# A change to a kernel

A Trainium2 kernel in raw Bass. Each change is traced through the code before it is run; then its result is given, and at the end why.

## The inputs

From the reference program:

~~~python
D_MODEL = 1024
BATCH = 1
SEQ = 1024
DEPTH = 1
DEC_BATCH = 8
DEC_SEQ = 1
PAST_LEN = 1024
PAGE_SIZE = 128
HEAD_DIM = 64
N_HEADS = 8
N_KV_HEADS = 2
GQA_GROUP = N_HEADS // N_KV_HEADS
WINDOW = 128
D_ATTN = N_HEADS * HEAD_DIM
D_KV = N_KV_HEADS * HEAD_DIM
D_LRU = 256
N_LRU_BLOCKS = 4
LRU_BLOCK = D_LRU // N_LRU_BLOCKS
LRU_CONV = 4
LRU_C = 8.0
D_SC = 256
SC_CONV = 3
D_MIX = D_ATTN + D_LRU + D_SC
D_IN = D_ATTN + 2 * D_KV + 2 * D_LRU + 3 * D_SC
D_FF = 2816
FFN_CONV = 3
EPS = 1e-6
kernel_name = "hymba_style_swa_rglru_shortconv_decoder_step"
_drawn_inputs = setup_inputs
def setup_inputs(seed: int = 0) -> dict:
    key = jax.random.key(seed)
    ks = jax.random.split(key, 32)
    nrm = jax.random.normal
    f32 = jnp.float32
    win = min(WINDOW, PAST_LEN)
    u = jax.random.uniform(ks[20], (DEPTH, D_LRU), f32, 0.9, 0.999)
    s = u ** (1.0 / LRU_C)
    lam = jnp.log(s) - jnp.log1p(-s)
    return {
        "x_prompt": nrm(ks[0], (BATCH, SEQ, D_MODEL), f32),
        "x_sample": nrm(ks[1], (DEC_BATCH, DEC_SEQ, D_MODEL), f32),
        "cache_k": nrm(ks[2], (DEPTH, DEC_BATCH, win, N_KV_HEADS, HEAD_DIM), f32),
        "cache_v": nrm(ks[3], (DEPTH, DEC_BATCH, win, N_KV_HEADS, HEAD_DIM), f32),
        "state_rglru": 0.5 * nrm(ks[4], (DEPTH, DEC_BATCH, D_LRU), f32),
        "state_lru_conv": 0.5 * nrm(ks[5], (DEPTH, DEC_BATCH, LRU_CONV - 1, D_LRU), f32),
        "state_sconv": 0.5 * nrm(ks[6], (DEPTH, DEC_BATCH, SC_CONV - 1, D_SC), f32),
        "state_ffn_conv": 0.5 * nrm(ks[7], (DEPTH, DEC_BATCH, FFN_CONV - 1, 2 * D_FF), f32),
        "g_mix": 1.0 + 0.02 * nrm(ks[8], (DEPTH, D_MODEL), f32),
        "w_in": nrm(ks[9], (DEPTH, D_MODEL, D_IN), f32) * D_MODEL ** -0.5,
        "sinks": 0.5 * nrm(ks[10], (DEPTH, N_HEADS), f32),
        "lru_conv_w": nrm(ks[11], (DEPTH, LRU_CONV, D_LRU), f32) * LRU_CONV ** -0.5,
        "lru_conv_b": 0.01 * nrm(ks[12], (DEPTH, D_LRU), f32),
        "lru_wa": nrm(ks[13], (DEPTH, N_LRU_BLOCKS, LRU_BLOCK, LRU_BLOCK), f32) * LRU_BLOCK ** -0.5,
        "lru_ba": 0.01 * nrm(ks[14], (DEPTH, D_LRU), f32),
        "lru_wi": nrm(ks[15], (DEPTH, N_LRU_BLOCKS, LRU_BLOCK, LRU_BLOCK), f32) * LRU_BLOCK ** -0.5,
        "lru_bi": 0.01 * nrm(ks[16], (DEPTH, D_LRU), f32),
        "lru_lambda": lam,
        "sc_conv_w": nrm(ks[17], (DEPTH, SC_CONV, D_SC), f32) * SC_CONV ** -0.5,
        "g_out": 1.0 + 0.02 * nrm(ks[18], (DEPTH, D_MIX), f32),
        "w_out": nrm(ks[19], (DEPTH, D_MIX, D_MODEL), f32) * D_MIX ** -0.5,
        "g_ffn": 1.0 + 0.02 * nrm(ks[21], (DEPTH, D_MODEL), f32),
        "w_up": nrm(ks[22], (DEPTH, D_MODEL, 2 * D_FF), f32) * D_MODEL ** -0.5,
        "ffn_conv_w": nrm(ks[23], (DEPTH, FFN_CONV, 2 * D_FF), f32) * FFN_CONV ** -0.5,
        "w_down": nrm(ks[24], (DEPTH, D_FF, D_MODEL), f32) * D_FF ** -0.5,
        "g_final": 1.0 + 0.02 * nrm(ks[25], (D_MODEL,), f32),
    }
def setup_inputs(seed=0):
    import zlib
    import numpy as np
    out = dict(_drawn_inputs(seed))
    spreads = {}
    factors = {'sinks': 8.0,
     'lru_ba': 8.0,
     'lru_bi': 8.0,
     'g_out': 29.919,
     'g_final': 21.907,
     'g_ffn': 7.19}
    for name, (base, spread) in spreads.items():
        noise = np.random.default_rng([zlib.crc32(name.encode()), seed]).standard_normal(out[name].shape)
        drawn = base * np.exp(spread * noise) if base else spread * noise
        out[name] = __import__('jax').numpy.asarray(drawn.astype(out[name].dtype))
    for name, factor in factors.items():
        out[name] = (out[name] * factor).astype(out[name].dtype)
    return out
~~~

## The kernel

This version passes the check below. Parts that the changes do not touch are left out, as marked.

~~~python
from contextlib import ExitStack
import numpy as np
import concourse.bass as bass
from concourse import mybir
F32 = mybir.dt.float32
F32R = mybir.dt.float32r
ALU = mybir.AluOpType
ACT = mybir.ActivationFunctionType
P = 128
D = 1024
KD = D // P
SEQ = 1024
NS = 8
T = SEQ + NS
NT = 3
TW = T // NT
# ... lines 17 to 19 left out
HG = 4
# ... lines 21 to 65 left out
    after, order = {}, []
# ... lines 67 to 93 left out
SIDE = [name for name, _ in ORDER if name[0] == "sample" or name in (("norm", "A", 0), ("norm", "C", 0), ("norm", "A", 1))]
MAIN = [name for name, _ in ORDER if name not in SIDE]
SQ_STEPS = (("x", 0), ("x", 1), ("x", 2), ("B", 0), ("A", 0), ("C", 0), ("A", 1), ("C", 1), ("A", 2), ("C", 2))
# ... lines 97 to 191 left out
def mid_banks(tp, t):
    return MID_BANKS[(3 * (tp - MID_PAIRS[0]) + mid_tiles(tp).index(t)) % 3]
# ... lines 194 to 219 left out
def halves_of(split):
    kind, n, x = split
    if kind == "S":
        return (S_PARTS.index(x),)
# ... lines 224 to 239 left out
def bank_free():
    last, free = {}, {}
    for key in phases(t_reads, lambda u: [("S", u, b) for b in range(3)]):
        kind, n, i = key[0], key[1], key[-1]
        b = S_BANKS[n % 2][i] if kind == "S" else mid_banks(n, key[2])[i] if kind == "M" else T_BANKS[n][i]
        free[key] = last.get(b, 0)
# ... lines 246 to 248 left out
def square_n(u, p):
    return 4 * (u - LAST_S[0]) + ("p2", "p7", "p3", "p4").index(p)
# ... lines 251 to 288 left out
def build(nc, dram, outs):
    ctx = ExitStack()
    with ctx:
        def sb(name, shape, dt=F32):
            return ctx.enter_context(nc.sbuf_tensor(name, shape, dt))
        def sem(name):
            return ctx.enter_context(nc.semaphore(name))
        x_sb = sb("x_sb", [P, KD, T])
        h_hi = sb("h_hi", [P, KD, T], F32R)
        h_lo = sb("h_lo", [P, KD, T], F32R)
        raw = [sb(f"raw{r}", [P, KD * P]) for r in range(RAW)]
        w_hi = [sb(f"w_hi{r}", [P, KD * P], F32R) for r in range(SPLIT)]
        w_lo = [sb(f"w_lo{r}", [P, KD * P], F32R) for r in range(SPLIT)]
        act_hi = [sb(f"act_hi{r}", [P, T], F32R) for r in range(2)]
        act_lo = [sb(f"act_lo{r}", [P, T], F32R) for r in range(2)]
        split_hi = w_hi + [a[:, 0:KD * P] for a in act_hi]
        split_lo = w_lo + [a[:, 0:KD * P] for a in act_lo]
        zb_base = nc.sbuf_base
        zb = sb("zb", [P, 11, T])
        hx_hi = nc.alloc_sbuf_tensor_at("hx_hi", [P, 3 * HALF, TW], F32R, offset=zb_base)
        hx_lo = nc.alloc_sbuf_tensor_at("hx_lo", [P, 3 * HALF, TW], F32R, offset=zb_base + 3 * HALF * TW * 4)
        q_sb = zb[:, 0:HG, :]
        k_sb = zb[:, 4, :]
        v_tok = zb[:, 5, 0:SEQ].rearrange("p (n d) -> p n d", n=NB)
        b_out = [zb[:, 6 + c, :] for c in range(2)]
# ... lines 314 to 320 stand in the diff
        sq_x = [sq] + [zb_flat[:, o:o + KD * TW].rearrange("p (k t) -> p k t", k=KD) for o in (0, 5 * T)]
# ... lines 322 to 327 stand in the diff
        const = sb("const", [P, n_const])
        at = [0]
        def cut(n):
            at[0] += n
            return const[:, at[0] - n:at[0]]
        gain_mix, gain_out, gain_ffn, gain_fin = (cut(KD) for _ in range(4))
        sinks = cut(8)
        sink_pairs = sinks.rearrange("p (g q c) -> p q g c", g=G, q=2)
        lru_cw = cut(8).rearrange("p (c k) -> p c k", c=2)
        lru_cb, lru_ba, lru_bi, lru_lam = (cut(2) for _ in range(4))
        sc_cw = cut(6).rearrange("p (c k) -> p c k", c=2)
        lru_st = cut(48).rearrange("p (c b k) -> p c b k", c=2, b=NS)
        h0 = cut(16).rearrange("p (c b) -> p c b", c=2)
        sc_st = cut(32).rearrange("p (c b k) -> p c b k", c=2, b=NS)
        sink_s = cut(2)
# ... lines 343 to 349 stand in the diff
        small = sb("small", [P, 64])
        neg_max = [small[:, 4 * b:4 * b + 4] for b in range(2)]
        maxes = [small[:, 8 + 4 * b:12 + 4 * b] for b in range(2)]
        sink_exp = [small[:, 16 + 4 * b:20 + 4 * b] for b in range(2)]
        sums = [small[:, 24 + 4 * b:28 + 4 * b] for b in range(2)]
        c8 = small[:, 32:34]
# ... lines 356 to 358 left out
        h_stage = sb("h_stage", [P, 2, NS + 1])
        lru_stage = sb("lru_stage", [P, 2, 3 + 3 * NS])
        sc_stage = sb("sc_stage", [P, 2, 2 + 2 * NS])
# ... lines 362 to 371 left out
        sq_a01 = gates[:, 0:HG * TW].rearrange("p (k t) -> p k t", k=HG)
        sq_c0 = gates[:, HG * TW:6 * TW].rearrange("p (k t) -> p k t", k=2)
# ... lines 374 to 393 left out
        s_q_own = xc[:, 520:520 + NS * 36].rearrange("p (b r) -> p b r", b=NS)[:, :, 0:HG]
# ... lines 395 to 397 left out
        pad_u = sb("pad_u", [P, PADC])[:, :]
# ... lines 399 to 440 left out
        score_ps = psum[:, 3 * 512:5 * 512].rearrange("p (c k) -> p c k", c=HG)
# ... lines 442 to 468 left out
        sq_ready, sq_sum_ready = sem("sq_ready"), sem("sq_sum_ready")
        consts_made = sem("consts_made")
# ... lines 471 to 488 left out
        def tile(t):
            return slice(t * TW, (t + 1) * TW)
# ... lines 491 to 516 left out
        def f32(ap):
            return ap.bitcast(F32)
# ... lines 519 to 525 left out
        def _(sp):
            w_dram = dram["w"]
            def load_slot(s):
# ... lines 529 to 533 left out
                elif u == RAW:
                    sp.wait_ge(task_done, done_at(("norm", "C", 2)))
# ... lines 536 to 554 left out
            def store_pair(j):
                if j in MIXED:
                    sp.wait_ge(pair_ready, MIXED.index(j) + 1)
# ... lines 558 to 620 left out
            for s in range(OUT_SLOT0, FFN_SLOT0 + RAW + 1):
# ... lines 622 to 626 left out
                if s == OUT_SLOT0 + 3:
                    sp.wait_ge(task_done, done_at(("norm", "A", 1)))
# ... lines 629 to 673 left out
            for q in range(12, len(LOADS)):
# ... lines 675 to 682 left out
                more = {("S", 0): (1, 1), ("S", 1): (1, 1), ("S", 2): (2, 2), ("S", 3): (1, 2), ("T", 4): (2, 2), ("T", 5): (2, 1),
                        ("T", 6): (2, 2), ("T", 7): (1, 3), ("S", 8): (1, 1), ("S", 9): (1, 1)}.get((kind, u), (0, 0))[c]
# ... lines 685 to 701 left out
            for m in range(HALF):
                sp.wait_ge(x2_back[m], 16)
            sp.wait_ge(x2_last_back, 32)
            sp.wait_ge(act_stored, 32 * NG)
            sp.wait_ge(kv_stored, 16 * 2)
            sp.wait_ge(stored, 16 * (7 + 4 * NT))
# ... lines 708 to 714 stand in the diff
                                    base=0, pattern=[[-1, P]], channel_multiplier=1).then_inc(consts_made, 1)
            link(nc.gpsimd.memset(half[:, :], 1.0))
            link(nc.gpsimd.affine_select(out=half[:, 0:1], in_=half[:, 0:1], compare_op=ALU.is_gt, fill=0.0,
                                         base=HD, pattern=[[0, 1]], channel_multiplier=-1))
            nc.gpsimd.affine_select(out=half[:, 1:2], in_=half[:, 1:2], compare_op=ALU.is_ge, fill=0.0,
                                    base=-HD, pattern=[[0, 1]], channel_multiplier=1).then_inc(consts_made, 1)
            def samples(pad):
                return pad[:, SEQ + 2:SEQ + 2 + 3 * NS].rearrange("p (b k) -> p b k", b=NS)
            def lo(s):
                pool.wait_ge(w_hi_ready, split_at(s))
                nc.gpsimd.tensor_tensor(split_lo[split_of(s)][:, :], raw_view[raw_of(s)],
                                        f32(split_hi[split_of(s)][:, :]), ALU.subtract).then_inc(w_lo_ready, 1)
# ... lines 727 to 729 left out
            pool.wait_ge(sq_ready, NT)
# ... lines 731 to 733 left out
            nc.gpsimd.affine_select(out=mask[:, WIN:], in_=mask[:, WIN:], compare_op=ALU.is_ge, fill=MASKED,
                                    base=0, pattern=[[-1, WIN]], channel_multiplier=1).then_inc(consts_made, 1)
# ... lines 736 to 761 left out
        def _(act):
            link = Link(act, a_link)
            def hi(s):
                act.wait_ge(raw_landed[raw_of(s)], landed_at(s))
                before = split_before(s)
                if before is not None:
                    act.wait_ge(job_done, last_job(before) + 1)
                nc.scalar.activation(split_hi[split_of(s)][:, :], raw_view[raw_of(s)], ACT.Copy).then_inc(w_hi_ready, 1)
            def square(src, dst):
                nc.scalar.activation(dst, src, ACT.Square).then_inc(sq_ready, 1)
# ... lines 772 to 776 left out
            act.wait_ge(consts_made, 2)
# ... lines 778 to 781 left out
            for t in range(NT):
# ... lines 783 to 794 left out
                if t == 1:
                    nc.scalar.activation(sq_x[0], x_sb[:, :, tile(0)], ACT.Square).then_inc(sq_ready, 1)
                    hi(2)
            root(("norm", "x", 0), rstd[:, tile(0)], D)
            for t in range(1, NT):
                nc.scalar.activation(sq_x[t], x_sb[:, :, tile(t)], ACT.Square).then_inc(sq_ready, 1)
# ... lines 801 to 864 left out
            def square_a(t):
                act.wait_ge(att_ready, (6, 12, UNITS)[t])
                if t:
                    act.wait_ge(task_done, done_at(("norm", "A", t - 1)))
# ... lines 869 to 871 left out
            def square_c(t):
                act.wait_ge(job_read, SB_JOB0 + 2 * t + 2)
                if t:
                    act.wait_ge(task_done, done_at(("pv", UNITS - 1)))
                    act.wait_ge(task_done, done_at(("norm", "C", t - 1)))
# ... lines 877 to 894 left out
            def x_part_hi(name):
                act.wait_ge(x_part_made, X_MADE.index(name) + 1)
# ... lines 897 to 905 left out
            def part(n, name):
                if n == 0 or n == 1 and name in SUMS:
                    act.wait_ge(job_done, last_job(split_before(FFN_SLOT0 + PART_HOME.index(name) // 2)) + 1)
# ... lines 909 to 985 left out
            def read_v1(n):
# ... lines 987 to 989 left out
                nc.scalar.activation(v1, bank["A"], ACT.Copy).then_inc(read_by_act, 1)
            def read_c11(n):
                act.wait_ge(product_done, product_at(n, "p2"))
                act.wait_ge(conv_done, 2 * n)
                nc.scalar.activation(pad_g[:, 2:2 + TW], bank["A"], ACT.Copy).then_inc(read_by_act, 1)
# ... lines 995 to 1030 left out
            def s_hi(u, part):
                act.wait_ge(down_done, HOME_FREE["S", u, part])
                if part in SUMS:
                    act.wait_ge(down_sum_ready, len(SUMS) * unit_rank(u) + SUMS.index(part) + 1)
# ... lines 1035 to 1040 left out
            def item_hi(n):
# ... lines 1042 to 1053 left out
                else:
                    act.wait_ge(down_done, DONE_N["M", MID_PAIRS[-1], {"b21": 0, "D3": 0, "b22": 1, "D4": 1}.get(name, 2), 1])
# ... lines 1056 to 1269 left out
            last_square(6)
            last_square(7)
            last_gain(6)
            fin_root(2)
            last_gain(7)
        @block.vector
# ... lines 1276 to 1287 stand in the diff
            def w_lo_ffn(s):
                dve.wait_ge(w_hi_ready, split_at(s))
                V.tensor_tensor(split_lo[split_of(s)][:, :], raw_view[raw_of(s)], f32(split_hi[split_of(s)][:, :]),
                                ALU.subtract).then_inc(w_lo_ready, 1)
            def samples(pad, k):
                return pad[:, SEQ + k - 1:SEQ + k - 1 + k * NS].rearrange("p (b k) -> p b k", b=NS)
            def x_split(t, ks):
                for k in ks:
                    dve.wait_ge(h_hi_ready, KD * t + k + 1)
                    V.scalar_tensor_tensor(out=h_lo[:, k, tile(t)], in0=x_sb[:, k, tile(t)],
                                           scalar=gain_mix[:, k:k + 1], in1=f32(h_hi[:, k, tile(t)]),
                                           op0=ALU.mult, op1=ALU.subtract).then_inc(h_ready, 1)
            def evac(j, dst, sample_dst=None):
# ... lines 1301 to 1304 left out
                if sample_dst is None or t < NT - 1:
# ... lines 1306 to 1313 left out
            V.tensor_tensor(w_lo[0][:, h0_], raw[0][:, h0_], f32(w_hi[0][:, h0_]), ALU.subtract).then_inc(w0_lo_half, 1)
            x_split(0, range(2))
            dve.wait_ge(w_hi_ready, 1)
            V.tensor_tensor(w_lo[0][:, h1_], raw[0][:, h1_], f32(w_hi[0][:, h1_]), ALU.subtract).then_inc(w_lo_ready, 1)
# ... lines 1318 to 1320 left out
            sq_tree("x", 0, KD, sq_x[0])
            x_split(2, range(KD))
            reciprocal(("norm", "x", 0), rstd[:, tile(0)])
            sq_tree("x", 1, KD, sq_x[1])
            evac(0, k_sb)
            sq_tree("x", 2, KD, sq_x[2])
# ... lines 1327 to 1337 left out
            def lru_constants():
                dve.wait_ge(lam_ready, 2)
                link(V.tensor_scalar(lam_t[:, 0:2], lru_lam, -1.0, 0.0, ALU.mult, ALU.max))
                link(V.tensor_tensor(c8, lam_t[:, 0:2], lam_t[:, 2:4], ALU.add))
                link(V.tensor_scalar(c8, c8, C_LRU, None, ALU.mult))
                V.tensor_scalar(neg_c8, c8, -1.0, None, ALU.mult).then_inc(c8_ready, 2)
            def conv_lru(c, part):
                s = samples(x_pad, 4)
                if part:
                    link(V.scalar_tensor_tensor(out=conv_t, in0=x_pad[:, 2:2 + XC], scalar=lru_cw[:, c, 2:3],
                                                in1=conv_t, op0=ALU.mult, op1=ALU.add))
                    V.scalar_tensor_tensor(out=xc[:, 0:SEQ], in0=x_pad[:, 3:3 + SEQ], scalar=lru_cw[:, c, 3:4],
                                           in1=conv_t[:, 0:SEQ], op0=ALU.mult, op1=ALU.add)
                    V.scalar_tensor_tensor(out=xc[:, SEQ:], in0=s[:, :, 3], scalar=lru_cw[:, c, 3:4],
                                           in1=conv_t[:, SEQ + 3:XC:4], op0=ALU.mult, op1=ALU.add).then_inc(xc_ready, 1)
# ... lines 1353 to 1356 left out
                link(V.tensor_scalar(conv_t, x_pad[:, 0:XC], lru_cw[:, c, 0:1], lru_cb[:, c:c + 1], ALU.mult, ALU.add))
                link(V.scalar_tensor_tensor(out=conv_t, in0=x_pad[:, 1:1 + XC], scalar=lru_cw[:, c, 1:2],
                                            in1=conv_t, op0=ALU.mult, op1=ALU.add))
# ... lines 1360 to 1362 left out
            def lru_root(c):
                dve.wait_ge(decay_ready, c + 1)
                link(V.tensor_tensor(b_out[c], r_a, r_a, ALU.mult))
                V.scalar_tensor_tensor(out=conv_t[:, 0:T], in0=b_out[c], scalar=1.0, in1=conv_t[:, 0:T],
                                       op0=ALU.add, op1=ALU.mult).then_inc(bx_ready, 1)
            def lru_scan(c):
                dve.wait_ge(root_done, c + 1)
                link(V.tensor_tensor(i_g, i_g, conv_t[:, 0:T], ALU.mult))
                V.tensor_tensor_scan(b_out[c][:, 0:SEQ], r_a[:, 0:SEQ], i_g[:, 0:SEQ], 0.0, ALU.mult, ALU.add)
                link(V.tensor_tensor(b_out[c][:, SEQ:], r_a[:, SEQ:], h0[:, c, :], ALU.mult))
                link(V.tensor_tensor(b_out[c][:, SEQ:], b_out[c][:, SEQ:], i_g[:, SEQ:], ALU.add))
# ... lines 1374 to 1376 left out
            def conv3(pad, w, tmp, out):
                link(V.tensor_scalar(tmp, pad[:, 0:YC], w(0), None, ALU.mult))
                link(V.scalar_tensor_tensor(out=tmp, in0=pad[:, 1:1 + YC], scalar=w(1), in1=tmp,
                                            op0=ALU.mult, op1=ALU.add))
                V.scalar_tensor_tensor(out=out[:, 0:SEQ], in0=pad[:, 2:2 + SEQ], scalar=w(2), in1=tmp[:, 0:SEQ],
                                       op0=ALU.mult, op1=ALU.add)
                return V.scalar_tensor_tensor(out=out[:, SEQ:], in0=samples(pad, 3)[:, :, 2], scalar=w(2),
                                              in1=tmp[:, SEQ + 2:YC:3], op0=ALU.mult, op1=ALU.add)
# ... lines 1385 to 1394 left out
            def sc_conv(c, part):
                tmp, out, w = conv_t[:, 0:YC], y_c[c], lambda k: sc_cw[:, c, k:k + 1]
                if part == 0:
# ... lines 1398 to 1402 left out
                    link(V.scalar_tensor_tensor(out=tmp, in0=pad3[:, 1:1 + YC], scalar=w(1), in1=tmp,
                                                op0=ALU.mult, op1=ALU.add))
                if part == 1:
                    if c:
                        dve.wait_ge(kv_stored, 16 * 2)
                    V.scalar_tensor_tensor(out=out[:, 0:SEQ], in0=pad3[:, 2:2 + SEQ], scalar=w(2), in1=tmp[:, 0:SEQ],
                                           op0=ALU.mult, op1=ALU.add)
                    link(V.scalar_tensor_tensor(out=out[:, SEQ:], in0=samples(pad3, 3)[:, :, 2], scalar=w(2),
                                                in1=tmp[:, SEQ + 2:YC:3], op0=ALU.mult, op1=ALU.add))
# ... lines 1412 to 1415 left out
            def score_max(u):
                b, half_, low = u % 2, u % 2, WIN if u < G else 0
                dve.wait_ge(scores_done, u + 1)
                if u == 0:
                    dve.wait_ge(consts_made, 5)
                if u >= 2:
                    dve.wait_ge(trans_done, u - 1)
                for c in range(HG):
                    h = c // 2 * HG + 2 * half_ + c % 2
                    ins = V.tensor_tensor_reduce(probs[b][:, c, low:], score_ps[:, c, low:], mask[:, low:], SCALE,
                                                 sinks[:, h:h + 1], ALU.add, ALU.max, maxes[b][:, c:c + 1])
# ... lines 1427 to 1429 left out
                V.tensor_tensor(sink_exp[b].rearrange("p (g c) -> p g c", g=G), sink_pairs[:, half_, :, :],
                                neg_max[b].rearrange("p (g c) -> p g c", g=G), ALU.add).then_inc(neg_max_ready, 1)
            def rescale(u):
                b, low = u % 2, WIN if u < G else 0
                dve.wait_ge(exp_done, u + 1)
                link(V.tensor_tensor(sums[b], sums[b], sink_exp[b], ALU.add))
                link(V.reciprocal(sums[b], sums[b]))
                for c in range(HG):
# ... lines 1438 to 1446 left out
            def bc(ap):
                return ap.unsqueeze(2).broadcast_to([ap.shape[0], NS, HG])
            def sample_task(k):
# ... lines 1450 to 1452 left out
                if k == 0:
# ... lines 1454 to 1460 left out
                    V.tensor_tensor(s_esink, sink_s[0:32, :], s_nmax, ALU.add).then_inc(s_neg_ready, 1)
                if k == 1:
                    dve.wait_ge(s_exp_done, 1)
                    link(V.tensor_tensor(s_sum, s_sum, s_esink, ALU.add))
# ... lines 1465 to 1476 left out
                if k == 3:
                    V.tensor_tensor(q_s, side_ps[:, 0:32].rearrange("p (b c) -> p b c", b=NS),
                                    s_bc.rearrange("p (b c) -> p b c", b=NS), ALU.add).then_inc(read_v, 1)
            for j in range(len(FIRST_JOBS), FILL_JOB0):
                s, t = z_job(j)
                if 28 <= j < 30:
                    reciprocal(("norm", "B", j - 28), rstd_b[:, tile(j - 28)])
# ... lines 1484 to 1489 left out
                elif s in LG_SLOTS:
                    evac(j, g_in[LG_SLOTS.index(s)])
# ... lines 1492 to 1502 left out
                    lru_root((j - 13) // 10)
                if j in (14, 24):
                    lru_scan((j - 14) // 10)
                if j in (20, 21):
                    n = j - 20
                    dve.wait_ge(task_done, done_at(("v", n)))
# ... lines 1509 to 1516 stand in the diff
                for c in range(2):
                    ins = V.scalar_tensor_tensor(out=b_out[c], in0=b_out[c], scalar=gain_out[:, 4 + c:5 + c], in1=rstd_b,
                                                 op0=ALU.mult, op1=ALU.mult)
                ins.then_inc(b_scaled, 1)
            def a_scale(t):
                for k in range(HG):
# ... lines 1523 to 1525 left out
            def fill_evac(n):
                j = FILL_JOB0 + n
                s, t = z_job(j)
                if s in SC_SLOTS:
                    evac(j, c_out[SC_SLOTS.index(s)])
                else:
                    c = SU_SLOTS.index(s)
# ... lines 1533 to 1548 left out
            def ab_lo(t, k0, k1):
                dve.wait_ge(h_hi_ready, X_SPLITS + 2 * t + 1)
                for k in range(k0, k1):
                    ins = V.tensor_tensor(h_lo[:, k, tile(t)], zb[:, (k if k < 4 else k + 2), tile(t)],
                                          f32(h_hi[:, k, tile(t)]), ALU.subtract)
# ... lines 1554 to 1561 left out
            def c_lo(t):
                dve.wait_ge(cm_ready, t + 1)
                dve.wait_ge(h_hi_ready, X_SPLITS + 2 * t + 2)
                for k in range(2):
                    ins = V.tensor_tensor(h_lo[:, 6 + k, tile(t)], c_out[k][:, tile(t)],
                                          f32(h_hi[:, 6 + k, tile(t)]), ALU.subtract)
                ins.then_inc(h_ready, 1)
            def x2_add(j):
# ... lines 1570 to 1575 left out
                V.tensor_tensor(x2_sum[t], x2_sum[t], x2_sq[i % 2], ALU.add).then_inc(x2_added, 1)
# ... lines 1577 to 1583 left out
            def x_diff(name, a, b, op):
                dve.wait_ge(x_part_made, X_MADE.index(name))
                V.tensor_tensor(x_f[name], x_f[a], x_f[b], op).then_inc(x_part_made, 1)
            def x_part_lo(name):
                dve.wait_ge(x_hi_ready, X_PARTS.index(name) + 1)
                V.tensor_tensor(x_lo[name], x_f[name], f32(x_hi[name]), ALU.subtract).then_inc(x_ready, 1)
            def out_evac(j):
# ... lines 1591 to 1593 left out
                V.tensor_tensor(x_sb[:, m, tile(t)], job_ps[(OUT_JOB0 + j) % 3], x_sb[:, m, tile(t)],
                                ALU.add).then_inc(job_read, 1)
            def raw_part(n, name):
                block, half_ = divmod(("a11", "a12", "a21", "a22").index(name), 2)
                return raw_view[raw_of(FFN_SLOT0 + 2 * n + block)][:, half_ * HALF * P:(half_ + 1) * HALF * P]
            def part_rest(n, name):
                dve.wait_ge(part_hi_ready, part_at(n, name))
                whole = part_sum[SUMS.index(name)] if name in SUMS else raw_part(n, name)
                V.tensor_tensor(part_lo[name], whole, f32(part_hi[name]), ALU.subtract).then_inc(part_lo_ready, 1)
            for i in range(UNITS):
# ... lines 1604 to 1606 left out
                if i == 0:
                    reciprocal(("norm", "B", NT - 1), rstd_b[:, tile(NT - 1)])
# ... lines 1609 to 1614 left out
                if i == 8:
                    sq_tree("A", 0, HG, sq_a01)
                if i == 10:
                    reciprocal(("norm", "A", 0), rstd_a[0])
# ... lines 1619 to 1624 left out
                if i == 13:
                    sq_tree("C", 0, 2, sq_c0)
                    ab_lo(0, 0, 6)
                if i == 14:
                    reciprocal(("norm", "C", 0), rstd_c[0])
# ... lines 1630 to 1643 left out
            sq_tree("A", 1, HG, sq_a01)
            w_lo_ffn(OUT_SLOT0 + 1)
            for o in range(NT * KD):
                if o == 0:
                    w_lo_ffn(OUT_SLOT0 + 2)
                elif o in SPLIT_OUT:
                    w_lo_ffn(OUT_SLOT0 + SPLIT_OUT[o])
                for j in SQ_AT.get(o, ()):
                    x2_add(j)
                if o == 17:
                    x_norm(1, "b12")
# ... lines 1655 to 1661 stand in the diff
                if o == 0:
                    reciprocal(("norm", "A", 1), rstd_a[1])
                    w_lo_ffn(OUT_SLOT0 + 3)
# ... lines 1665 to 1675 stand in the diff
                if o == 6:
                    c_lo(1)
                if o == 7:
                    reciprocal(("norm", "A", 2), rstd_a[2])
                if o == 8:
                    a_scale(2)
                if o == 9:
                    reciprocal(("norm", "C", 2), rstd_c[2])
# ... lines 1684 to 1704 left out
                if o == 19:
                    x_diff("D1", "b11", "b12", ALU.subtract)
                if o == 20:
                    x_diff("D3", "b12", "b22", ALU.subtract)
                    x_diff("D2", "b22", "D1", ALU.add)
# ... lines 1710 to 1712 left out
            def part_add(n, name):
# ... lines 1714 to 1719 left out
                right = part_sum[SUMS.index(b)] if b in SUMS else raw_part(n, b)
                V.tensor_tensor(part_sum[SUMS.index(name)], raw_part(n, a), right, ALU.add).then_inc(part_sum_ready, 1)
            def read_v2(n):
                dve.wait_ge(product_done, product_at(n, "p6"))
                dve.wait_ge(read_by_act, act_read(n, "V1"))
                V.tensor_tensor(v2, v1, bank["B"], ALU.subtract).then_inc(read_by_dve, 1)
            def read_v3(n):
                dve.wait_ge(product_done, product_at(n, "p7"))
                V.tensor_tensor(v3, bank["B"], v1, ALU.subtract).then_inc(read_by_dve, 1)
            def read_c22(n):
                dve.wait_ge(product_done, product_at(n, "p5"))
                dve.wait_ge(read_by_dve, dve_read(n, "V3"))
                V.tensor_tensor(pad_u[:, 2 + TW:2 + 2 * TW], v3, bank["C"], ALU.subtract).then_inc(read_by_dve, 1)
            def read_c21(n):
                dve.wait_ge(product_done, product_at(n, "p4"))
                V.tensor_tensor(pad_u[:, 2:2 + TW], bank["B"], v1, ALU.subtract).then_inc(read_by_dve, 1)
            def read_c12(n):
                dve.wait_ge(product_done, product_at(n, "p3"))
                dve.wait_ge(read_by_dve, dve_read(n, "V2"))
                V.tensor_tensor(pad_g[:, 2 + TW:2 + 2 * TW], bank["C"], v2, ALU.add).then_inc(read_by_dve, 1)
            def tap_1(n, c):
                dve.wait_ge(tap_done, 2 * n + (2, 1)[c])
                pad, tmp, k = (pad_g, pad_u)[c], (tmp_g, tmp_u)[c], 3 * (2 * n + c) + 1
                link(V.scalar_tensor_tensor(out=tmp, in0=pad[:, 1:1 + YC], scalar=ffn_cw[:, k:k + 1], in1=tmp,
                                            op0=ALU.mult, op1=ALU.add))
            def tap_2(n, c):
                pad, tmp, y, k = (pad_g, pad_u)[c], (tmp_g, tmp_u)[c], (y_g, y_u)[c], 3 * (2 * n + c) + 2
                V.scalar_tensor_tensor(out=y[:, 0:SEQ], in0=pad[:, 2:2 + SEQ], scalar=ffn_cw[:, k:k + 1], in1=tmp[:, 0:SEQ],
                                       op0=ALU.mult, op1=ALU.add)
                V.scalar_tensor_tensor(out=y[:, SEQ:], in0=samples(pad, 3)[:, :, 2], scalar=ffn_cw[:, k:k + 1],
                                       in1=tmp[:, SEQ + 2:YC:3], op0=ALU.mult, op1=ALU.add).then_inc(conv_done, 1)
# ... lines 1751 to 1755 left out
            def pair_diffs(j):
                f0, f1 = act_f
                dve.wait_ge(act_ready, 2 * j + 2)
                link(V.tensor_tensor(act_diff[:, tile(0)], f0[:, tile(0)], f0[:, tile(1)], ALU.subtract))
                V.tensor_tensor(f0[:, tile(1)], f0[:, tile(1)], f1[:, tile(1)], ALU.subtract)
                link(V.tensor_tensor(act_diff[:, tile(1)], f1[:, tile(1)], act_diff[:, tile(0)], ALU.add))
                V.tensor_tensor(act_diff[:, tile(2)], f1[:, tile(0)], act_diff[:, tile(1)], ALU.subtract).then_inc(pair_ready, 1)
            def t_lo(tp, c):
                e, s, n = t_entry(tp, c), down_slot("T", tp, c), 2 * chunks_of("T", tp) * P
                dve.wait_ge(down_hi, SPLIT_N["T", tp, c])
                V.tensor_tensor(split_lo[e][:, 0:n], raw_view[raw_of(s)][:, 0:n], f32(split_hi[e][:, 0:n]), ALU.subtract).then_inc(down_lo, 1)
            def s_lo(u, part):
                dve.wait_ge(down_hi, SPLIT_N["S", u, part])
                hi_, lo_ = unit_home(split_hi, u, part), unit_home(split_lo, u, part)
                if part in SUMS:
                    V.tensor_tensor(lo_, unit_sum(u, part), f32(hi_), ALU.subtract).then_inc(down_lo, 1)
                else:
                    V.tensor_tensor(by_chunk(lo_), unit_block(u, part), by_chunk(f32(hi_)), ALU.subtract).then_inc(down_lo, 1)
            def unit_sums(u):
# ... lines 1775 to 1782 left out
                for k, (name, a, b) in enumerate((("S1", "a21", "a22"), ("S2", "a11", "S1"), ("S3", "a11", "a21"), ("S4", "a12", "S2"))):
                    if b in SUMS:
                        dve.wait_ge(down_sum_ready, n + SUMS.index(b) + 1)
                    right = by_chunk(unit_sum(u, b)) if b in SUMS else unit_block(u, b)
                    V.tensor_tensor(by_chunk(unit_sum(u, name)), unit_block(u, a), right, ALU.add).then_inc(down_sum_ready, 1)
            def item_lo(n):
                item = X_ITEMS[n]
                dve.wait_ge(act_hi_ready, n + 1)
                V.tensor_tensor(item_home(y_lo, item), item_stage(item), f32(item_home(y_hi, item)), ALU.subtract).then_inc(act_split, 1)
            def s_read(u, p):
# ... lines 1793 to 1800 left out
                V.tensor_tensor(y, y, src, ALU.subtract if p in ("p5", "p6") else ALU.add).then_inc(down_read, 1)
            def t_read(tp, i):
# ... lines 1803 to 1806 left out
                V.tensor_tensor(y, y, down_ps[T_BANKS[tp][i]], ALU.add).then_inc(down_read, 1)
            def join_x2(m):
                dve.wait_ge(x2_last_back, 32)
                y = x_sb[:, m, tile(2)]
                V.tensor_tensor(y, y, x2_stage[m // HALF][:, m % HALF, :], ALU.add).then_inc(x2_joined, 1)
            def mid_read(tp, t):
                for i in range(2):
# ... lines 1814 to 1818 left out
                    V.tensor_tensor(y, y, down_ps[mid_banks(tp, t)[i]], ALU.add).then_inc(down_read, 1)
            def mid_add(u, p):
# ... lines 1821 to 1823 left out
                total = total_sq[s_output(u, p)[1]]
# ... lines 1825 to 1827 left out
                V.tensor_tensor(total, total, square_ps[k % 2], ALU.add).then_inc(fin_added, 1)
            def last_add(m):
# ... lines 1830 to 1834 left out
                V.tensor_tensor(last_sq[g], last_sq[g], last_tmp[k % 2], ALU.add).then_inc(last_added, 1)
# ... lines 1836 to 1839 left out
            def fin_scale(t, m, ready):
                V.tensor_tensor(x_sb[:, m:m + 2, tile(t)], x_sb[:, m:m + 2, tile(t)],
                                rstd[:, tile(t)].unsqueeze(1).broadcast_to([P, 2, TW]), ALU.mult).then_inc(ready, 1)
# ... lines 1843 to 2091 left out
        def _(pe):
            mm = nc.tensor.matmul
            def passes(out, chunks):
                n = 3 * len(chunks)
                at = 0
                for wh, wl, xh, xl in chunks:
                    for a, b in ((wh, xh), (wh, xl), (wl, xh)):
                        ins = mm(out, a, b, start=(at == 0), stop=(at == n - 1))
# ... lines 2100 to 2110 left out
            def first_job(f, slot0, ready):
# ... lines 2112 to 2118 left out
                for k in range(KD):
# ... lines 2120 to 2124 left out
                    for a, b in ((wh, h_hi), (wh, h_lo), (wl, h_hi)):
                        ins = mm(first_ps[f], a, b[:, k, tile(t)], start=(at == 0), stop=(at == 3 * KD - 1))
                        at += 1
                return ins
            def gates(c, w):
# ... lines 2130 to 2132 left out
                for t in range(NT):
# ... lines 2134 to 2139 left out
                    mm(gate_ps[t], gate_w[:, col:col + P], xc[:, tile(t)], start=True, stop=True).then_inc(gates_done, 1)
            def fill(i, lo, hi):
                for chunk in range(FILLS * i + lo, FILLS * i + hi):
# ... lines 2143 to 2150 left out
                    mm(out, wh, h_hi[:, k, tile(t)], start=(k == 0), stop=False)
                    mm(out, wh, h_lo[:, k, tile(t)], start=False, stop=False)
                    ins = mm(out, wl, h_hi[:, k, tile(t)], start=False, stop=(k == KD - 1))
                    if k == KD - 1:
                        ins.then_inc(job_done, 1)
            def task(name):
                same = SIDE if name in SIDE else MAIN
                n = same.index(name)
                if n:
# ... lines 2160 to 2162 left out
                    pe.wait_ge(read_a if ORDER[TASK[before]][1] == "A" else read_v, read_at(before))
                out_ps = side_ps if name in SIDE else task_ps
                kind = name[0]
                if kind == "norm":
                    _, which, t = name
                    if which == "X":
                        pe.wait_ge(x2_added, (KD - 1) * (t + 1))
# ... lines 2170 to 2178 stand in the diff
                        ins = nc.tensor.transpose(task_ps[:, b * P:(b + 1) * P], vT[:, n * WIN:(n + 1) * WIN], ident[:, :])
                if kind == "pv":
                    u = name[1]
                    n = u // 2
                    pe.wait_ge(probs_t_ready, u + 1)
                    blocks = [1] if n == 0 else [0, 1]
                    for b in blocks:
                        for g in range(G):
                            ins = mm(task_ps[g * HD:(g + 1) * HD, 0:2 * WIN], v_tok[:, n - 1 + b, g * HD:(g + 1) * HD],
# ... lines 2188 to 2192 left out
            def sample(k):
                if k == 0:
                    pe.wait_ge(s_ready, 1)
                    pe.wait_ge(cache_landed, 32)
                    pe.wait_ge(read_a, read_at(("norm", "B", NT - 1)))
                    for b in range(NS):
                        for g in range(G):
                            rows = slice(g * HD, (g + 1) * HD)
                            mm((side_ps, task_ps)[g][0:32, 0:WIN], s_q[rows, b, :], ck[rows, b, :], start=(b == 0), stop=(b == NS - 1))
                    return mm(side_ps[0:32, WIN:WIN + 2], s_qk, half[:, :], start=True, stop=True)
                if k == 2:
# ... lines 2204 to 2206 left out
                    for g in range(G):
                        ins = mm(side_ps[g * HD:(g + 1) * HD, 64:96], ones[0:32, 0:HD], s_diag[:, g, :], start=True, stop=True)
                    return ins
                for b in range(NS):
                    for g in range(G):
                        o = b * HG
                        ins = mm(side_ps[g * HD:(g + 1) * HD, o:o + HG], cv[:, b, g * HD:(g + 1) * HD],
                                 s_pt[:, g * 32 + o:g * 32 + o + HG], start=True, stop=True)
                return ins
            def scores(u):
# ... lines 2217 to 2220 left out
                for c in range(2):
                    for g in range(G):
                        rows = slice(g * HD, (g + 1) * HD)
                        ins = mm(score_ps[:, 2 * g + c, low:], q_sb[rows, 2 * half_ + c, n * WIN:(n + 1) * WIN],
                                 k_sb[rows, (n - 1) * WIN + low:(n + 1) * WIN], start=True, stop=True)
                ins.then_inc(scores_done, 1)
            def transposes(u):
# ... lines 2228 to 2230 left out
                for s in ([1] if u < G else [0, 1]):
                    for c in range(HG):
# ... lines 2233 to 2235 left out
            pe.wait_ge(consts_made, 4)
            for j in range(FILL_JOB0):
# ... lines 2238 to 2241 left out
                if j in (10, 11, 19, 20):
                    gates(j // 16, (10, 11, 19, 20).index(j) % 2)
                if j == 20:
                    pe.wait_ge(job_read, NT * (V_SLOT + 1))
                for name in AFTER.get(j, []):
                    task(name)
            for i in range(UNITS):
# ... lines 2249 to 2252 left out
                early = AFTER.get(("early", i), [])
# ... lines 2254 to 2259 left out
                for name in AFTER.get(("step", i), []):
# ... lines 2261 to 2263 left out
                for name in AFTER.get(("late", i), []):
                    task(name)
            for j in range(NT * KD):
# ... lines 2267 to 2271 left out
                if j == 2:
                    pe.wait_ge(read_a, read_at(("norm", "A", 1)))
# ... lines 2274 to 2278 left out
                for k in range(KD):
# ... lines 2280 to 2283 left out
                    for a, b in ((wh, xh), (wh, xl), (wl, xh)):
                        ins = mm(out, a, b, start=(at == 0), stop=(at == 3 * KD - 1))
                        at += 1
                ins.then_inc(job_done, 1)
                for name in AFTER.get(J, []):
# ... lines 2289 to 2291 left out
            def first_product(name):
                *pairs, to = FIRST_PRODUCTS[name]
                for c, (part, x) in enumerate(pairs):
                    pe.wait_ge(part_lo_ready, part_at(0, part))
                    pe.wait_ge(x_ready, X_PARTS.index(x) + 1)
# ... lines 2297 to 2509 left out
~~~

## The check

Each version is built for the chip and then run in the instruction-level simulator with its race detector on. The run must end, and the outputs must be finite and agree with the reference within bounds. A version can fail by a data race, a semaphore race, a deadlock, NaN or inf, wrong values, a read of memory that it has not written, or a refusal by the build. The simulator fills memory that was never written with NaN and refuses most reads of bytes that still belong to an earlier tile.

## Change 1, to the kernel above

~~~diff
--- before.py
+++ after.py
@@ -314,7 +314,9 @@
         c_out = [zb[:, 8 + c, :] for c in range(2)]
         rstd = zb[:, 10, :]
         zb_flat = zb[:, :, :].rearrange("p k t -> p (k t)")
+        att_base = nc.sbuf_base
         att = sb("att", [P, 9 * TW])
+        att_r = nc.alloc_sbuf_tensor_at("att_r", [P, 9 * TW], F32R, offset=att_base)
         probs = [att[:, b * 1024:(b + 1) * 1024].rearrange("p (c k) -> p c k", c=HG) for b in range(2)]
         probs_t = att[:, 2048:3072].rearrange("p (s q) -> p s q", s=2)
         sq = att[:, 0:KD * TW].rearrange("p (k t) -> p k t", k=KD)
@@ -322,6 +324,9 @@
         sq_b = att[:, 0:2 * T].rearrange("p (c t) -> p c t", c=2)
         sq_a = att[:, 0:HG * TW].rearrange("p (k t) -> p k t", k=HG)
         sq_c = att[:, HG * TW:6 * TW].rearrange("p (k t) -> p k t", k=2)
+        sq_b_r = att_r[:, 0:2 * T].rearrange("p (c t) -> p c t", c=2)
+        sq_a_r = att_r[:, 0:2 * TW].rearrange("p (k t) -> p k t", k=2)
+        sq_c_r = att_r[:, HG * TW:6 * TW].rearrange("p (k t) -> p k t", k=2)
         x2_sum = [att[:, o * TW:(o + 1) * TW] for o in (6, 0, 1)]
         x2_sq = [att[:, (7 + b) * TW:(8 + b) * TW] for b in range(2)]
         n_const = 4 * KD + 8 + 2 * (4 + 1 + 1 + 1 + 1 + 3) + 2 * 8 * (3 + 1 + 2) + 2 + 2 * NF * 3
@@ -343,7 +348,8 @@
         ffn_cw = cut(2 * NF * 3)
         ffn_st = sb("ffn_st", [P, 2 * NF * 16])
         ffn_tail = sb("ffn_tail", [P, 2 * NF * 2])
-        ones = sb("ones", [P, P])
+        ones_r = sb("ones_r", [P, P], F32R)
+        ones = ones_r[:, :].bitcast(F32)
         ident = sb("ident", [P, P])
         half = sb("half", [P, 2])
         eps = sb("eps", [P, 1])
@@ -708,7 +714,8 @@
         @block.gpsimd
         def _(pool):
             link = Link(pool, p_link)
-            nc.gpsimd.memset(ones[:, :], 1.0).then_inc(consts_made, 1)
+            link(nc.gpsimd.memset(half[:, :], 1.0))
+            nc.gpsimd.tensor_copy(ones_r[:, :], half[:, 0:1].broadcast_to([P, P])).then_inc(consts_made, 1)
             nc.gpsimd.memset(eps[:, :], EPS).then_inc(consts_made, 1)
             link(nc.gpsimd.memset(ident[:, :], 0.0))
             nc.gpsimd.affine_select(out=ident[:, :], in_=ident[:, :], compare_op=ALU.not_equal, fill=1.0,
@@ -1276,12 +1283,17 @@
         def _(dve):
             V = nc.vector
             link = Link(dve, v_link)
-            def sq_tree(which, t, n, sq):
+            def sq_tree(which, t, n, sq, parts=None):
                 dve.wait_ge(sq_ready, SQ_STEPS.index((which, t)) + 1)
                 while n > 2:
                     n //= 2
                     link(V.tensor_tensor(sq[:, 0:n, :], sq[:, 0:n, :], sq[:, n:2 * n, :], ALU.add))
-                V.tensor_tensor(sq[:, 0, :], sq[:, 0, :], sq[:, 1, :], ALU.add).then_inc(sq_sum_ready, 1)
+                if parts is None:
+                    V.tensor_tensor(sq[:, 0, :], sq[:, 0, :], sq[:, 1, :], ALU.add).then_inc(sq_sum_ready, 1)
+                    return
+                link(V.tensor_tensor(sq[:, 0, :], sq[:, 0, :], sq[:, 1, :], ALU.add))
+                link(V.tensor_copy(parts[:, 1, :], sq[:, 0, :]))
+                V.tensor_tensor(parts[:, 0, :], sq[:, 0, :], f32(parts[:, 1, :]), ALU.subtract).then_inc(sq_sum_ready, 1)
             def reciprocal(name, dst):
                 dve.wait_ge(read_a, read_at(name))
                 link(V.reciprocal(dst, dst))
@@ -1509,8 +1521,7 @@
                     V.tensor_copy(v_tok[:, 4 * n:4 * n + 4, :],
                                   task_ps[:, :].rearrange("p (n d) -> p n d", n=4)).then_inc(read_v, 1)
                 if j == 25:
-                    dve.wait_ge(sq_ready, SQ_STEPS.index(("B", 0)) + 1)
-                    V.tensor_tensor(sq_b[:, 0, :], sq_b[:, 0, :], sq_b[:, 1, :], ALU.add).then_inc(sq_sum_ready, 1)
+                    sq_tree("B", 0, 2, sq_b, sq_b_r)
                 if j in LO_AT:
                     w_lo_ffn(LO_AT[j])
             def b_scale():
@@ -1655,7 +1666,7 @@
                 if o == 18:
                     x_part_lo("b12")
                 if o == 2:
-                    sq_tree("C", 1, 2, sq_c)
+                    sq_tree("C", 1, 2, sq_c, sq_c_r)
                 out_evac(o)
                 if o < 2:
                     att_evac(UNITS - 2 + o)
@@ -1665,11 +1676,11 @@
                 if o == 1:
                     a_scale(1)
                 if o == 4:
-                    sq_tree("C", 2, 2, sq_c)
+                    sq_tree("C", 2, 2, sq_c, sq_c_r)
                 if o in (3, 4):
                     ab_lo(1, 3 * (o - 3), 3 * (o - 2))
                 if o == 3:
-                    sq_tree("A", 2, HG, sq_a)
+                    sq_tree("A", 2, HG, sq_a, sq_a_r)
                 if o == 4:
                     reciprocal(("norm", "C", 1), rstd_c[1])
                     c_scale(1)
@@ -2170,9 +2181,14 @@
                         total = x2_sum[t]
                     else:
                         pe.wait_ge(sq_sum_ready, SQ_STEPS.index((which, 0 if which == "B" else t)) + 1)
-                        total = {"x": sq_x[t][:, 0, :], "B": sq_b[:, 0, tile(t)], "A": (sq_a if t > 1 else sq_a01)[:, 0, :],
-                                 "C": (sq_c if t else sq_c0)[:, 0, :]}[which]
-                    ins = mm(out_ps[:, 0:TW], ones[:, :], total, start=True, stop=True)
+                        total = {"x": sq_x[t][:, 0, :], "B": None, "A": sq_a01[:, 0, :], "C": sq_c0[:, 0, :]}[which]
+                    parts = {("B", 0): sq_b_r[:, :, tile(0)], ("B", 1): sq_b_r[:, :, tile(1)], ("B", 2): sq_b_r[:, :, tile(2)],
+                             ("A", 2): sq_a_r, ("C", 1): sq_c_r, ("C", 2): sq_c_r}.get((which, t))
+                    if parts is not None:
+                        mm(out_ps[:, 0:TW], ones_r[:, :], parts[:, 1, :], start=True, stop=False)
+                        ins = mm(out_ps[:, 0:TW], ones_r[:, :], parts[:, 0, :], start=False, stop=True)
+                    else:
+                        ins = mm(out_ps[:, 0:TW], ones[:, :], total, start=True, stop=True)
                 if kind == "v":
                     for b in range(4):
                         n = 4 * name[1] + b
~~~

### Trace

1. The hunks, in order.
- Hunk 1: `att_r`, an F32R tensor of `[P, 9*TW]` placed at `att_base`, the same bytes as `att`.
- Hunk 2: views `sq_b_r`, `sq_a_r`, `sq_c_r` of `att_r`.
- Hunk 3: `ones` becomes an F32 bitcast of a new F32R tensor `ones_r`.
- Hunk 4: Pool fills `ones_r` by a linked memset of `half` and a broadcast `tensor_copy`; `consts_made` is touched.
- Hunk 5: `sq_tree` gains `parts`: sum, copy to `parts[:,1]`, remainder to `parts[:,0]`; `sq_sum_ready`, `v_link`.
- Hunk 6: the B sum at `j == 25` goes through `sq_tree`.
- Hunks 7 and 8: ("C",1), ("C",2), ("A",2) pass their `_r` views.
- Hunk 9: PE issues two accumulating F32R matmuls into `out_ps[:, 0:TW]` for B0 to B2, A2, C1, C2.

2. Shapes. T = 1032, TW = 344, `att` has 3096 elements per partition. `sq_b_r` covers 0:2064, `sq_a_r` 0:688, `sq_c_r` 1376:2064. Each lies inside 3096 and inside the range of its F32 twin (`sq_a` 0:1376). `att_base = nc.sbuf_base` is read just before `sb("att", ...)`, so the offset matches provided `sb` adds no padding; `att_r` takes no new space, and `ones_r` has the size of `ones`.

3. Semaphore counts. `consts_made` is raised once by the old memset and once by the new copy, so the waits for 2, 4 and 5 keep their meaning. `sq_tree` raises `sq_sum_ready` once on either branch. For B, n = 2 skips the `while`, the wait is `SQ_STEPS.index(("B",0)) + 1` = 4 as in the removed line, and one increment follows. PE still waits for 4 (B), 8 (C1), 9 (A2), 10 (C2). No wait left with the removed block.

4. Values in `sq_tree`, for C1. `sq[:,0]` (1376:1720) receives the sum. The copy writes the F32R-rounded sum to `parts[:,1]` (1720:2064), over the second addend, which the linked add has already read. The subtraction reads `sq[:,0]` and `f32(parts[:,1])` and writes `parts[:,0]`, the same bytes as `sq[:,0]`, element for element. Both earlier instructions are wrapped in `link`, so the read-after-write pairs are ordered as far as `Link` waits after each; its body is left out. For A2, n = 4 halves once (0:688 += 688:1376), then the same three steps run on 0:344 and 344:688. High part plus remainder restores the sum.

5. Do reads under one name meet bytes written under the other? The subtraction reads `sq[:,0]` under `att`, last written under `att` by the add. It reads `parts[:,1]` under `att_r`, written by the copy. PE reads both halves under `att_r`, both written under that name before `sq_sum_ready` rises. After PE, `att` bytes 0:2064 belong to `att_r`, so the next reads under `att` need a fresh write. C2: ACT's `square_c(2)` rewrites the squares after `task_done` for ("norm","C",1). `probs[b][:, c, low:]` is written by `score_max` before use; with low = WIN for u < G, columns 0:WIN stay unwritten, and `transposes` takes only `s` in `[1]` for those units. `x2_sum` (o = 6, 0, 1) and `x2_sq` (7, 8): the first write of `x2_sum` is in left-out lines, while the printed `x2_add` adds in place. `x2_sum[1]` sits on 0:344 and `x2_sum[2]` on 344:688; PE waits for `(KD - 1) * (t + 1)` adds, seven adds for eight squares, which fits a first square written straight into the sum under `att`.

6. Is the lifetime of the second half longer now? Before, `sq_b[:,1]` (1032:2064) was free once DVE had added; now PE reads it until ("norm","B",2) ends. The first writer after that is `score_max`: u = 0 writes `probs[0]` (0:1024), u = 1 writes `probs[1]` (1024:2048). Both wait on `scores_done`. B2 reads 688:1032 in the old code, which overlaps `probs[0]`, so B2 precedes `scores(0)` on PE or is otherwise ordered before u = 0. The Trainium skill, "TensorE: Matmul & The Clock Gate", states that matmuls start and end in program order, so the added read of 1720:2064 belongs to the same task and ends before `task_done` rises on its last matmul. At i = 0 DVE runs `reciprocal(("norm","B",2))`, which waits on `read_a` for B2; `score_max(1)` comes later on DVE. ACT's later writes of `probs_t` (from 2048) follow its own B2 root.

7. The same question for A2 and C. C1's second half is rewritten by `square_c(2)` only after `done_at(("norm","C",1))`. C2's halves 1376:2064 border `x2_sum[0]` (2064:2408) without overlap; SP waits on `done_at(("norm","C",2))` at `u == RAW`. A2's second half 344:688 is `x2_sum[2]`, its first half `x2_sum[1]`. The writer of `x2_sum[2]` follows an `out_evac` of tile 2, whose job needs `h_ready` from `ab_lo(2)`, behind `a_scale(2)` at o = 8 and `reciprocal(("norm","A",2))` at o = 7. That chain puts it after PE's read.

8. Pool. The new sequence is `link(memset half)`, copy reading `half[:, 0:1]`, `memset eps`, `link(memset ident)`, `affine_select ident`, then the old `link(memset(half[:, :], 1.0))`. The copy reads after the linked memset, so that pair closes. Does anything order the copy's read of `half` before the second memset's write? The copy raises `consts_made` only, and Pool never waits on it in the printed lines. Between them stands `link(memset ident)`: Pool waits for completion of an instruction issued after the copy. The Trainium skill, "GPSIMD Engine Reference", says that each core keeps its own 16 partitions and starts the next instruction after finishing its share of the previous one, and that the hazard concerns partitions written by a different core. The copy broadcasts along the free dimension, each partition reading its own `half` element, so when the `ident` memset is complete on all cores each core has finished its share of the copy. The write-after-read is closed by that link. The passing code has `ident`, `half` ordered the same way only for writes, so this rests on the cited page.

9. Legality. Matmul operands `ones_r` and `parts` are both F32R, N = 344 ≤ 512 fits one bank, start on the first and stop on the second, with no matmul between. Both producers write with an F32R output dtype: the Pool copy, and DVE's copy and subtraction. Pool already writes F32R in `lo`. The remaining users read `ones` as an F32 bitcast of 1.0, exact after rounding. The Trainium skill does not say whether the build limits a stride-0 source on a Pool copy or F32 writes to bytes that an F32R alias feeds to PE; `hx_hi` aliases `zb` by the same call, which shows the call builds.

10. Weighing. No count, shape or bank fault follows. The riskiest new access is the Pool copy's read of `half` against the later memset, closed by `link(nc.gpsimd.memset(ident[:, :], 0.0))`; a race detector that credits only the copy's own semaphore would report it. Next come a build check on the aliased F32R bytes and an ownership refusal in left-out lines. None is shown by the printed code, so a pass is forecast.

Verdict before the run: it passes the check (chance of passing: 66 in 100).

### Result

The version passed the check.

## Why change 1 passed

A near version read memory that it had not written, or went out of bounds:

~~~text
RuntimeError: Attempt to read data for sbuf tensor att (id: 23) accessed memory that's potentially conflicting with
  - att_r_51 (line 319, 
~~~

From that version to this one:

~~~diff
--- before.py
+++ after.py
@@ -1294,5 +1294,5 @@
                 link(V.tensor_tensor(sq[:, 0, :], sq[:, 0, :], sq[:, 1, :], ALU.add))
                 link(V.tensor_copy(parts[:, 1, :], sq[:, 0, :]))
-                V.tensor_tensor(parts[:, 0, :], sq[:, 0, :], sq[:, 1, :], ALU.subtract).then_inc(sq_sum_ready, 1)
+                V.tensor_tensor(parts[:, 0, :], sq[:, 0, :], f32(parts[:, 1, :]), ALU.subtract).then_inc(sq_sum_ready, 1)
             def reciprocal(name, dst):
                 dve.wait_ge(read_a, read_at(name))
~~~

The change makes `att_r` a second name for the bytes of `att`, and the checker refuses most reads of bytes last written under another tensor's name. This rule comes from the check's statement and the message.

The tightest place is the tail of `sq_tree`. `link(V.tensor_copy(parts[:, 1, :], sq[:, 0, :]))` writes the second half under `att_r`: 1032:2064 for B, 1720:2064 for C, 344:688 for A2. The subtraction reads that half as `f32(parts[:, 1, :])`, a bitcast that keeps the name `att_r`. Its other input, `sq[:, 0, :]`, was last written under `att` by the linked add. PE reads both halves under `att_r` after `sq_sum_ready` rises.

The near version read the same bytes as `sq[:, 1, :]`, under `att`, after the copy had handed them to `att_r`. The message names that pair of tensors: a read of `att` conflicting with `att_r_51`. The part printed names no instruction; the subtraction is the only line that differs, and likely the B call at `j == 25` met it first. The old code also read `sq[:, 1, :]`, but there its last write was under `att` (for A2, by DVE's halving add). Both spellings address the same bytes, so a chip would likely compute alike (not run).

The trace in hindsight. Step 5 decided it: it asked under which name each half was last written and found `parts[:,1]` read under `att_r`.

Steps 4 to 7 rested partly on left-out lines: the body of `Link`, the first write of `x2_sum`, the order of B2 before `scores(0)`, and the chain from `a_scale(2)` to `x2_sum[2]`. Step 10 ranked the Pool read of `half` above the ownership refusal that the near run met.

The result settles, for the build and simulator, the broadcast Pool copy, the F32R alias, the second memset of `half` and later reads under `att`. It settles nothing about the chip.

To carry over. When a change places a second tensor over existing SBUF bytes with `alloc_sbuf_tensor_at`, check for each read which name last wrote those bytes. After a write through the alias, most reads must use the alias (bitcast if needed) until the original name writes again.
